# A change to a kernel

A Trainium2 kernel in Tile. Each change is traced through the code before it is run; then its result is given, and at the end why.

## The inputs

From the reference program:

~~~python
D_MODEL = 1024
BATCH = 1
SEQ = 512
DEPTH = 1
DEC_BATCH = 8
DEC_SEQ = 4
PAST_LEN = 2048
PAGE_SIZE = 128
D_ATT = D_MODEL // 2
D_SSM = D_MODEL - D_ATT
HEAD_DIM = 64
N_HEADS = D_ATT // HEAD_DIM
SSM_GROUP = 16
N_SSM_GROUPS = D_SSM // SSM_GROUP
SSM_STATE = 64
BRANCHES = ((128, 1), (512, 4), (2048, 16))
W_MAX = max(w for w, _ in BRANCHES)
N_BUCKETS = 32
MAX_DISTANCE = W_MAX
D_FF = ((8 * D_MODEL // 3 + 127) // 128) * 128
D_PLE = 256
D_IN = 3 * D_ATT + D_SSM
BLOCK_Q = 128
EPS = 1e-6
NEG = -1e30
kernel_name = 'hybrid_dilated_attn_s5_decoder_step'
_drawn_inputs = setup_inputs
def setup_inputs(seed: int = 0) -> dict:
    key = jax.random.key(seed)
    ks = iter(jax.random.split(key, 40))
    f32 = jnp.float32
    def nrm(shape, scale):
        return scale * jax.random.normal(next(ks), shape, f32)
    def gain(shape):
        return 1.0 + 0.05 * jax.random.normal(next(ks), shape, f32)
    cache_len = min(W_MAX, PAST_LEN)
    G, N, I = N_SSM_GROUPS, SSM_STATE, SSM_GROUP
    return {
        'x_prompt': nrm((BATCH, SEQ, D_MODEL), 1.0),
        'x_sample': nrm((DEC_BATCH, DEC_SEQ, D_MODEL), 1.0),
        'p_prompt': nrm((DEPTH, BATCH, SEQ, D_PLE), 1.0),
        'p_sample': nrm((DEPTH, DEC_BATCH, DEC_SEQ, D_PLE), 1.0),
        'cache_k': nrm((DEPTH, DEC_BATCH, cache_len, N_HEADS, HEAD_DIM), 1.0),
        'cache_v': nrm((DEPTH, DEC_BATCH, cache_len, N_HEADS, HEAD_DIM), 1.0),
        'state_ssm_re': nrm((DEPTH, DEC_BATCH, G, N), 0.1),
        'state_ssm_im': nrm((DEPTH, DEC_BATCH, G, N), 0.1),
        'rel_bias': nrm((N_BUCKETS, N_HEADS), 0.5),
        'w_in': nrm((DEPTH, D_MODEL, D_IN), D_MODEL ** -0.5),
        'w_out': nrm((DEPTH, D_MODEL, D_MODEL), D_MODEL ** -0.5),
        'norm_mix': gain((DEPTH, D_MODEL)),
        'norm_att_out': gain((DEPTH, D_ATT)),
        'norm_ssm_out': gain((DEPTH, D_SSM)),
        'norm_ffn': gain((DEPTH, 2, D_MODEL)),
        'ffn_w_gate': nrm((DEPTH, 2, D_MODEL, D_FF), D_MODEL ** -0.5),
        'ffn_w_up': nrm((DEPTH, 2, D_MODEL, D_FF), D_MODEL ** -0.5),
        'ffn_w_down': nrm((DEPTH, 2, D_FF, D_MODEL), D_FF ** -0.5),
        'ssm_a_re': -0.5 * jnp.exp(nrm((DEPTH, G, N), 0.02)),
        'ssm_a_im': jnp.pi * jnp.arange(N, dtype=f32)[None, None, :] + nrm((DEPTH, G, N), 0.02),
        'ssm_log_dt': jax.random.uniform(next(ks), (DEPTH, G), f32, math.log(1e-3), math.log(1e-1)),
        'ssm_b_re': nrm((DEPTH, G, N, I), (2 * I) ** -0.5),
        'ssm_b_im': nrm((DEPTH, G, N, I), (2 * I) ** -0.5),
        'ssm_c_re': nrm((DEPTH, G, I, N), (2 * N) ** -0.5),
        'ssm_c_im': nrm((DEPTH, G, I, N), (2 * N) ** -0.5),
        'ssm_d': nrm((DEPTH, D_SSM), 1.0),
        'w_glu': nrm((DEPTH, D_SSM, D_SSM), D_SSM ** -0.5),
        'b_glu': nrm((DEPTH, D_SSM), 0.01),
        'norm_ple': gain((DEPTH, D_MODEL)),
        'w_ple_gate': nrm((DEPTH, D_MODEL, D_MODEL), D_MODEL ** -0.5),
        'w_ple_proj': nrm((DEPTH, D_PLE, D_MODEL), D_PLE ** -0.5),
        'norm_final': gain((D_MODEL,)),
    }
def setup_inputs(seed=0):
    import zlib
    import numpy as np
    out = dict(_drawn_inputs(seed))
    spreads = {}
    factors = {'ssm_a_re': 17.137, 'b_glu': 24.797, 'norm_ple': 8.0}
    for name, (base, spread) in spreads.items():
        noise = np.random.default_rng([zlib.crc32(name.encode()), seed]).standard_normal(out[name].shape)
        drawn = base * np.exp(spread * noise) if base else spread * noise
        out[name] = __import__('jax').numpy.asarray(drawn.astype(out[name].dtype))
    for name, factor in factors.items():
        out[name] = (out[name] * factor).astype(out[name].dtype)
    return out
~~~

## The kernel

This version passes the check below. Parts that the changes do not touch are left out, as marked.

~~~python
import math
from contextlib import ExitStack
import numpy as np
import concourse.bass as bass
import concourse.tile as tile
from concourse import mybir
from concourse.masks import make_identity
from concourse._compat import with_exitstack
F32 = mybir.dt.float32
F32R = mybir.dt.float32r
I32 = mybir.dt.int32
AF = mybir.ActivationFunctionType
ALU = mybir.AluOpType
AX = mybir.AxisListType
P = 128
D = 1024
KB = D // P
S = 512
DB, DS = 8, 4
NS = DB * DS
NT = S + NS
HT = NT // 2
FF = 2816
FB = FF // P
DA = 512
HB = DA // P
NH, HD = 8, 64
G, N, I = 32, 64, 16
T = 8
NC = S // T
CC = NC + 2 * DB
CY = NC + DB
PAST = 2048
EPS = 1e-6
NEG = -1e30
BRANCHES = ((128, 1), (512, 4), (2048, 16))
NBUCK = 32
NFAR = 96
# ... lines 39 to 44 stand in the diff
    exact = NBUCK // 2
    ratio = np.log(np.maximum(dist, 1) / exact) / np.log(2048 / exact)
    large = np.minimum(exact + (ratio * (NBUCK - exact)).astype(np.int64), NBUCK - 1)
    return np.where(dist < exact, dist, large)
def _shape_constants():
    oh = np.zeros((NBUCK + 1, OHC), np.float32)
    def put(cols, dist, branches):
        dist = np.asarray(dist, np.int64)
        cnt = np.zeros(dist.shape, np.int64)
        for b in branches:
            w, d = BRANCHES[b]
            cnt += (dist >= 0) & (dist <= w) & (dist % d == 0)
# ... lines 57 to 67 left out
    for t in range(DS):
        put(OHB + t * P + p, P + t - p, (0,))
        bt = np.arange(NS)
# ... lines 71 to 80 left out
def decoder_step(ctx: ExitStack, tc: tile.TileContext, a: dict, o: list):
    nc = tc.nc
    V, A, PE, SP, Q = nc.vector, nc.scalar, nc.tensor, nc.sync, nc.gpsimd
    def dram(t, off, dims):
        return bass.AP(tensor=t.tensor, offset=t.offset + off, ap=dims)
    base = ctx.enter_context(tc.tile_pool(name="base", bufs=1))
    wpool = ctx.enter_context(tc.tile_pool(name="wpool", bufs=1))
    small = ctx.enter_context(tc.tile_pool(name="small", bufs=2))
    dpool = ctx.enter_context(tc.tile_pool(name="dpool", bufs=1, space=bass.MemoryType.DRAM))
    def sb(pool, shape, name, dt=F32, **kw):
        return pool.tile(shape, dt, name=name, **kw)
    qD = dpool.tile([NS, DA], F32, name="qD")
    btD = dpool.tile([NH, P, 641], F32, name="btD")
    rvD = dpool.tile([NH, 640], F32, name="rvD")
    pD = dpool.tile([8, P, 512], F32, name="pD")
    coD = dpool.tile([8, P, 576], F32, name="coD")
    mD = dpool.tile([P, G, P], F32, name="mD")
    tabD = dpool.tile([4, P, 512], F32, name="tabD")
    ident = sb(base, [P, P], "ident")
# ... lines 100 to 106 left out
    gains = sb(base, [P, 6, KB], "gains")
    x = sb(base, [P, KB, NT], "x")
    xh = [sb(base, [P, HB, NT], f"xh{i}", F32R) for i in range(2)]
    xl = [sb(base, [P, HB, NT], f"xl{i}", F32R) for i in range(2)]
# ... lines 111 to 113 left out
    bglu = sb(base, [P, HB], "bglu")
    dsk = sb(base, [P, HB], "dsk")
    bfar = sb(base, [P, NH], "bfar")
    bnear = sb(base, [P, NH], "bnear")
    bb1 = sb(base, [P, DS, NH], "bb1")
    bnew = sb(base, [NS, DB, DS, NH], "bnew")
    h0 = sb(base, [P, 2, DB, 16], "h0")
    hA = sb(base, [P, 2, DB, 16], "hA")
    r8 = sb(base, [P, 16], "r8")
    hfin = sb(base, [P, 2, 16], "hfin")
    hs = sb(base, [P, 2, DB, 16], "hs")
    wlist, wsplit = [], []
    def wplan(src, nk):
        wlist.append((src, nk))
# ... lines 128 to 134 stand in the diff
            lo = wpool.tile([P, 8, P], F32R, name="wlo", bufs=WB)
            V.tensor_tensor(lo[:, :nk, :], raw[:, :nk, :], hi[:, :nk, :].bitcast(F32), ALU.subtract)
            wsplit.append((hi, lo))
    wused = [0]
    def wtile():
        while len(wsplit) < WB - 1:
            n = len(wsplit)
            wemit()
            if len(wsplit) == n:
                break
        w = wsplit.pop(0)
        wused[0] += 1
        return w
    def wsrc(w, ncol, k0, nk, c0):
        return dram(w, k0 * P * ncol + c0, [[ncol, P], [P * ncol, nk], [1, P]])
    def mm3(ps, w, k, zh, zl, first, last):
        hi, lo = w
        for n, (wt, z) in enumerate(((hi, zh), (hi, zl), (lo, zh))):
            for h in range(2):
                PE.matmul(ps[:, h, :HT], wt[:, k, :], z[:, h * HT:(h + 1) * HT],
                          start=first and n == 0, stop=last and n == 2)
    def xk(k):
        return xh[k // HB][:, k % HB, :], xl[k // HB][:, k % HB, :]
    def v2(ap):
        return ap.rearrange("p (h n) -> p h n", h=2)
# ... lines 160 to 174 left out
    class Stat:
        def __init__(self, n):
            self.n = n
            self.acc = sb(small, [P, NT], "sacc", bufs=2)
            self.k = 0
        def add(self, src):
            if self.k == 0:
                A.activation(self.acc, src, AF.Square)
            else:
                sq = tmp()
                A.activation(sq, src, AF.Square)
                V.tensor_add(self.acc, self.acc, sq)
            self.k += 1
        def finish(self):
            pt = psm()
            for i in range(4):
                PE.matmul(pt[:, i:i + 1], self.acc[:, i * P:(i + 1) * P], ones[:, 0:1], start=True, stop=True)
            PE.matmul(pt[:NS, 4:5], self.acc[:, S:], ones[:, 0:1], start=True, stop=True)
            ms = sb(small, [P, 4, 5], "ms")
            V.memset(ms[:, 0, 4:5], 1.0)
            V.tensor_scalar(ms[:, 0, 0:4], pt[:, 0:4], 1.0 / self.n, EPS, ALU.mult, ALU.add)
            V.tensor_scalar(ms[:NS, 0, 4:5], pt[:NS, 4:5], 1.0 / self.n, EPS, ALU.mult, ALU.add)
            rsqrt_small(ms[:, 0, :], ms[:, 1, :], ms[:, 2, :], ms[:, 3, :])
            pb = psm2()
            for i in range(5):
                w = P if i < 4 else NS
                dg = sb(small, [P, P], "diag", bufs=2)
                V.tensor_scalar(dg[:w, :w], ident[:w, :w], ms[:w, 3, i:i + 1], None, ALU.mult)
                PE.matmul(flat(pb)[:, i * P:i * P + w], ones[:w, :], dg[:w, :w], start=True, stop=True)
            rb = sb(small, [P, NT], "rstd", bufs=2)
            A.copy(rb, flat(pb)[:, :NT])
            return rb
# ... lines 207 to 215 left out
    def split_gain(src, g, hi, lo):
        A.activation(hi, src, AF.Copy, scale=g)
        V.scalar_tensor_tensor(lo, src, g, hi.bitcast(F32), ALU.mult, ALU.subtract)
    def split(src, hi, lo):
        A.copy(hi, src)
        V.tensor_tensor(lo, src, hi.bitcast(F32), ALU.subtract)
    cur = {}
    def tmp():
        return cur["s2"].tile([P, NT], F32, name="s2", tag="s2")
    def s2(shape, name, dt=F32):
        return cur["s2"].tile(shape, dt, name=name, tag="s2")
    def psm(shape=None, name="sm"):
        return cur["sm"].tile(shape or [P, 512], F32, name=name, tag="sm")
    def psm2():
        return cur["acc"].tile([P, 2, 512], F32, name="acc", tag="acc")
    acc = psm2
    def phase(st, n_acc, n_sm, n_s2):
        cur["acc"] = st.enter_context(tc.tile_pool(name="psA", bufs=n_acc, space=bass.MemoryType.PSUM))
        cur["sm"] = st.enter_context(tc.tile_pool(name="psS", bufs=n_sm, space=bass.MemoryType.PSUM))
        cur["s2"] = st.enter_context(tc.tile_pool(name="tmps", bufs=n_s2))
    FG = ((0, 11), (11, 11))
    def ffn_plan(idx):
        wg, wu, wd = (a[n][0, idx] for n in ("ffn_w_gate", "ffn_w_up", "ffn_w_down"))
        for f0, nf in FG:
            for f in range(nf):
                for w in (wg, wu):
                    wplan(wsrc(w, FF, 0, KB, (f0 + f) * P), KB)
            n1 = (nf + 1) // 2
            for m in range(KB):
                for k0, nk in ((0, n1), (n1, nf - n1)):
                    wplan(wsrc(wd, D, f0 + k0, nk, m * P), nk)
    def ffn(idx, hpool, rstd, after_x, work):
        for gi, (f0, nf) in enumerate(FG):
            hh = sb(hpool, [P, nf, NT], "hh", F32R, bufs=1)
            hl = sb(hpool, [P, nf, NT], "hl", F32R, bufs=1)
            for f in range(nf):
                pg = acc()
                w = wtile()
                for k in range(KB):
                    mm3(pg, w, k, *xk(k), k == 0, k == KB - 1)
                g1 = tmp()
                V.tensor_tensor(v2(g1), pg[:, :, :HT], v2(rstd()), ALU.mult)
                A.activation(g1, g1, AF.Silu)
                pu = acc()
                w = wtile()
                for k in range(KB):
                    mm3(pu, w, k, *xk(k), k == 0, k == KB - 1)
                u1 = tmp()
                V.tensor_tensor(v2(u1), pu[:, :, :HT], v2(rstd()), ALU.mult)
                V.tensor_tensor(u1, u1, g1, ALU.mult)
                split(u1, hh[:, f, :], hl[:, f, :])
                some_copy()
                work()
            n1 = (nf + 1) // 2
            for m in range(KB):
                ps = acc()
                for k0, nk in ((0, n1), (n1, nf - n1)):
                    w = wtile()
                    for k in range(nk):
                        kk = k0 + k
                        mm3(ps, w, k, hh[:, kk, :], hl[:, kk, :], kk == 0, kk == nf - 1)
                V.scalar_tensor_tensor(v2(x[:, m, :]), ps[:, :, :HT], 0.5, v2(x[:, m, :]), ALU.mult, ALU.add)
# ... lines 278 to 281 left out
    def next_norm(gidx, st):
        def f(m):
            st.add(x[:, m, :])
            zh, zl = xk(m)
            split_gain(x[:, m, :], gains[:, gidx, m:m + 1], zh, zl)
        return f
    class Lazy:
        def __init__(self, st):
            self.st, self.v = st, None
        def __call__(self):
            if self.v is None:
                self.v = self.st.finish()
            return self.v
    ffn_plan(0)
    for m in (0, 1, 2, 3, 12, 13, 14, 15, 4, 5, 6, 7, 8, 9, 10, 11):
        wplan(wsrc(a["w_in"][0], 2048, 0, KB, m * P), KB)
    for m in range(4):
        wplan(wsrc(a["w_glu"][0], DA, 0, 4, m * P), 4)
    for half in (1, 0):
        for m in range(KB):
            wplan(wsrc(a["w_out"][0], D, 4 * half, 4, m * P), 4)
    ffn_plan(1)
    for m in range(KB):
        wplan(wsrc(a["w_ple_proj"][0], D, 0, 2, m * P), 2)
        wplan(wsrc(a["w_ple_gate"][0], D, 0, KB, m * P), KB)
    def setup(pool, s4):
        V.tensor_reduce(sel_h, ident.rearrange("p (x h) -> p h x", h=NH), AX.X, ALU.add)
        V.tensor_reduce(sel_t, ident.rearrange("p (t x) -> p t x", x=NH), AX.X, ALU.add)
        V.tensor_reduce(sel_i, ident.rearrange("p (g i) -> p i g", i=I), AX.X, ALU.add)
        oh = sb(pool, [NBUCK + 1, OHC], "oh")
        Q.dma_start(oh, a["const_oh"])
        bm = sb(pool, [NS, DB], "bm")
        Q.dma_start(bm, a["const_bm"])
        rel = sb(pool, [NBUCK + 1, NH], "rel")
        V.memset(rel, 1.0)
        Q.dma_start(rel[:NBUCK, :], a["rel_bias"])
        ps = psm()
# ... lines 319 to 332 left out
        for c0, n in ((0, 512), (512, 128)):
# ... lines 334 to 347 left out
        ps = psm()
# ... lines 349 to 392 left out
        sh, ch = col(), col()
        V.scalar_tensor_tensor(e1, zi, -1.0, zi, ALU.mult, ALU.max)
        A.activation(sh, zi, AF.Sin, scale=0.5)
        A.activation(ch, e1, AF.Sin, scale=-0.5, bias=halfpi)
        uc, us = col(), col()
# ... lines 398 to 410 left out
        def cmul(xr, xi, ar, ai, br, bi, t1, t2, neg_im=False):
# ... lines 412 to 459 left out
        for c4 in range(4):
# ... lines 461 to 487 left out
        for c4 in range(4):
# ... lines 489 to 515 left out
        for _ in range(3):
# ... lines 517 to 526 left out
        for hf in range(2):
            r_ = slice(8 * hf, 8 * hf + 8)
            tab = [s2([P, 8, NC], "tab") for _ in range(2)]
            t1, t2 = s2([P, 8, 32], "tt"), s2([P, 8, 32], "tt")
# ... lines 531 to 534 left out
            for k in (1, 2, 4, 8, 16, 32):
# ... lines 536 to 538 left out
                br, bi = (tab[i][:, :, k:k + 1].to_broadcast([P, 8, n]) for i in range(2))
# ... lines 540 to 550 left out
        t1, t2 = s2([P, DB, 16], "ht"), s2([P, DB, 16], "ht")
# ... lines 552 to 554 left out
    with ExitStack() as st:
# ... lines 556 to 564 left out
        ps = psm()
# ... lines 566 to 570 left out
        for i in range(5):
            w = P if i < 4 else NS
            for hf in range(2):
                xt = s2([P, 512], "xt")
                src = a["x_prompt"] if i < 4 else a["x_sample"]
# ... lines 576 to 579 left out
                dst = x[:, 4 * hf:4 * hf + 4, i * P:i * P + w]
                if n % 2:
                    V.tensor_copy(dst, ps[:, :, :w])
                else:
                    A.copy(dst, ps[:, :, :w])
                n += 1
        st0 = Stat(D)
        f = next_norm(0, st0)
        for m in range(KB):
            f(m)
        gen = setup(spool, None)
        def work():
            next(gen, None)
        st1 = Stat(D)
        r0 = Lazy(st0)
        ffn(0, hpool, r0, next_norm(1, st1), work)
        for _ in gen:
# ... lines 597 to 607 stand in the diff
        vt = sb(big, [P, 4, DA], "vt")
# ... lines 609 to 657 stand in the diff
                    for g in range(4):
# ... lines 659 to 679 stand in the diff
                cr, ci = tab[0][:, r_, :], tab[1][:, r_, :]
                V.tensor_tensor(t1, pss[0][:, :, :NC], cr, ALU.mult)
                V.tensor_tensor(t2, pss[1][:, :, :NC], ci, ALU.mult)
                V.tensor_tensor(gs[0][:, r_, :], t1, t2, ALU.add)
                V.tensor_tensor(t1, pss[1][:, :, :NC], cr, ALU.mult)
                V.tensor_tensor(t2, pss[0][:, :, :NC], ci, ALU.mult)
                V.tensor_tensor(gs[1][:, r_, :], t1, t2, ALU.subtract)
                for i in range(2):
# ... lines 688 to 701 stand in the diff
                V.tensor_copy(hfin[:, i, R_], H[i][:, :, NC])
                V.memset(H[i][:, :, 0], 0.0)
                V.tensor_copy(H[i][:, :, NC:CY], h0[:, i, :, R_].rearrange("p b r -> p r b"))
            yield
            for bl in range(2):
                prb = 2 * hf + bl
# ... lines 708 to 718 stand in the diff
                        PE.matmul(pss[gp][:, r, :], UC[:, 8 * bl + 2 * r + gp, 0:CY], mm[:, 2 * r + gp, :],
                                  start=True, stop=False)
                    for i in range(2):
                        for gp in range(2):
                            pr = slice(64 * gp, 64 * gp + 64)
                            PE.matmul(pss[gp][:, r, :], H[i][pr, 4 * bl + r, 0:CY], om[i][pr, r, :],
                                      start=False, stop=i == 1)
# ... lines 726 to 733 stand in the diff
                        PE.transpose(ps[:, t, :], ys[:, 4 * th + t].rearrange("c g o -> c (g o)"), ident[:CY, :CY])
                    A.copy(z[:, :S].rearrange("p (c t) -> p t c", t=T)[:, 4 * th:4 * th + 4, :], ps[:, :, :NC])
# ... lines 736 to 844 stand in the diff
                for m in range(4):
# ... lines 846 to 868 stand in the diff
            V.tensor_tensor(mx[:NFAR], mx[:NFAR], fs(0, NFAR), ALU.max)
# ... lines 870 to 876 stand in the diff
            pm = psm()
# ... lines 878 to 904 stand in the diff
                PE.matmul(po[32 * b4:32 * b4 + 32, :], sc[:, 2, b4], vb[b4], start=True, stop=False)
            for b4 in range(4):
                PE.matmul(po[32 * b4:32 * b4 + 32, :], sc[:NS, 3, b4], vs, start=False, stop=False)
            for fi_, (src, np_, pz_) in enumerate(((far, NFAR, pz0), (near, P, pz1))):
# ... lines 909 to 947 stand in the diff
        for i in range(2):
            PE.transpose(ps[:, P * (i + 1):P * (i + 2)], hs[:, i].rearrange("p b r -> p (b r)"), ident)
        so = s2([P, 3 * P], "so")
        A.copy(so[:32, :P], ps[:32, :P])
        A.copy(so[:, P:], ps[:, P:3 * P])
        for i in range(2):
            SP.dma_start(dram(o[4 + i], 0, [[P, 16], [1, P]]), so[16 * i:16 * i + 16, :P])
            SP.dma_start(dram(o[8 + i], 0, [[P, P], [1, P]]), so[:, P * (i + 1):P * (i + 2)])
    with ExitStack() as st:
        phase(st, 3, 2, 8)
        st3 = Stat(D)
        with ExitStack() as st_h:
            hpool = st_h.enter_context(tc.tile_pool(name="hpool2", bufs=1))
# ... lines 961 to 967 left out
        for i in range(5):
            w = P if i < 4 else NS
            pt = s2([P, 256], "pt")
            src = a["p_prompt"] if i < 4 else a["p_sample"]
# ... lines 972 to 982 left out
        for m in range(KB):
# ... lines 984 to 987 left out
            pg = acc()
# ... lines 989 to 1008 left out
        ms = sb(small, [P, 4, 5], "ms")
# ... lines 1010 to 1028 left out
        with tc.manual_schedule(engines=ENG):
# ... lines 1030 to 1044 left out
~~~

## The check

Each version is built for the chip and then run in the instruction-level simulator with its race detector on. The run must end, and the outputs must be finite and agree with the reference within bounds. A version can fail by a data race, a semaphore race, a deadlock, NaN or inf, wrong values, a read of memory that it has not written, or a refusal by the build. The simulator fills memory that was never written with NaN and refuses most reads of bytes that still belong to an earlier tile. Tile gives a tile its slot at its first write; tiles of one tag take their slots in the order in which the code first writes them, while other ready work may be reordered; a deadlock over slots is found when the kernel is built.

## Change 1, to the kernel above

~~~diff
--- before.py
+++ after.py
@@ -39,6 +39,7 @@
 OHF, OHN, OHB, OHW, OHP = 0, 96, 224, 736, 864
 OHC = OHP + 640
 WB = 3
+RB = 3
 TS = True
 ENG = {mybir.EngineType.SP}
 def _bucket(dist):
@@ -128,7 +129,7 @@
     def wemit():
         if len(wsplit) + wused[0] < len(wlist):
             src, nk = wlist[len(wsplit) + wused[0]]
-            raw = wpool.tile([P, 8, P], F32, name="raw", bufs=4)
+            raw = wpool.tile([P, 8, P], F32, name="raw", bufs=RB)
             SP.dma_start(raw[:, :nk, :], src)
             hi = wpool.tile([P, 8, P], F32R, name="whi", bufs=WB)
             A.copy(hi[:, :nk, :], raw[:, :nk, :])
@@ -597,11 +598,14 @@
             pass
     st2 = Stat(D)
     with ExitStack() as st:
-        phase(st, 2, 4, 12)
+        phase(st, 2, 4, 6)
         big = st.enter_context(tc.tile_pool(name="big", bufs=1))
         s4p = st.enter_context(tc.tile_pool(name="s4p", bufs=6))
         f5p = st.enter_context(tc.tile_pool(name="f5p", bufs=2))
+        sp5 = st.enter_context(tc.tile_pool(name="sp5", bufs=7))
         s4 = lambda shape, name: s4p.tile(shape, F32, name=name, tag="s4")
+        kq = s4
+        s5 = lambda shape, name: sp5.tile(shape, F32, name=name, tag="s5")
         rstd = Lazy(st1)
         qT = sb(big, [P, HB, NT], "qT")
         kT = sb(big, [P, HB, NT], "kT")
@@ -609,49 +613,62 @@
         vs = sb(big, [NS, DA], "vs")
         qbd = sb(big, [P, HB, DB, 8], "qbd")
         V.memset(qbd, 0.0)
-        def proj(m):
+        f2 = lambda t: t.rearrange("p a b -> p (a b)")
+        def proj():
             ps = acc()
             w = wtile()
             for k in range(KB):
                 mm3(ps, w, k, *xk(k), k == 0, k == KB - 1)
             return ps
-        for m in range(4):
-            ps = proj(m)
+        def cmul_(xr, xi, ar, ai, br, bi, t1, t2):
+            V.tensor_tensor(t1, ar, br, ALU.mult)
+            V.tensor_tensor(t2, ai, bi, ALU.mult)
+            V.tensor_tensor(xr, t1, t2, ALU.subtract)
+            V.tensor_tensor(t1, ar, bi, ALU.mult)
+            V.tensor_tensor(t2, ai, br, ALU.mult)
+            V.tensor_tensor(xi, t1, t2, ALU.add)
+        def q_tile(m):
+            ps = proj()
             V.scalar_tensor_tensor(v2(qT[:, m, :]), ps[:, :, :HT], 0.125, v2(rstd()), ALU.mult, ALU.mult)
-        pq = psm([NS, 512])
-        for m in range(4):
-            PE.transpose(pq[:, m * P:(m + 1) * P], qT[:, m, S:], ident)
-        qs = s2([NS, 512], "qs")
-        A.copy(qs, pq)
-        SP.dma_start(qD, qs)
-        for e in range(2):
-            pr = slice(64 * e, 64 * e + 64)
-            A.copy(qbd[pr, :, :, 4 * e:4 * e + 4], qT[pr, :, S:].rearrange("p m (b t) -> p m b t", b=DB))
+        def q_rows():
+            pq = psm([NS, 512])
+            for m in range(4):
+                PE.transpose(pq[:, m * P:(m + 1) * P], qT[:, m, S:], ident)
+            qs = s2([NS, 512], "qs")
+            A.copy(qs, pq)
+            Q.dma_start(qD, qs)
+            for e in range(2):
+                pr = slice(64 * e, 64 * e + 64)
+                A.copy(qbd[pr, :, :, 4 * e:4 * e + 4], qT[pr, :, S:].rearrange("p m (b t) -> p m b t", b=DB))
+        us = {}
         zt = {}
+        def u_tile(hf, bl):
+            if bl == 0:
+                u = us[hf] = f5p.tile([P, 2, T, CC], F32, name="u", tag="u")
+                V.memset(u[:, :, 4:8, NC:CY], 0.0)
+                V.memset(u[:, :, 0:4, CY:], 0.0)
+            ps = proj()
+            ub = us[hf][:, bl]
+            for h in range(2):
+                n0, n1 = h * HT, min((h + 1) * HT, S)
+                V.tensor_tensor(ub[:, :, n0 // T:n1 // T].rearrange("p s c -> p c s"),
+                                ps[:, h, :n1 - n0].rearrange("p (c s) -> p c s", s=T),
+                                rstd()[:, n0:n1].rearrange("p (c s) -> p c s", s=T), ALU.mult)
+            for s0, c0 in ((0, NC), (4, CY)):
+                V.tensor_tensor(ub[:, s0:s0 + 4, c0:c0 + DB].rearrange("p s c -> p c s"),
+                                ps[:, 1, S - HT:HT].rearrange("p (c s) -> p c s", s=DS),
+                                rstd()[:, S:].rearrange("p (c s) -> p c s", s=DS), ALU.mult)
         def s5_half(hf):
-            u = f5p.tile([P, 2, T, CC], F32, name="u", tag="u")
-            V.memset(u[:, :, 4:8, NC:CY], 0.0)
-            V.memset(u[:, :, 0:4, CY:], 0.0)
-            for bl in range(2):
-                ps = proj(12 + 2 * hf + bl)
-                ub = u[:, bl]
-                for h in range(2):
-                    n0, n1 = h * HT, min((h + 1) * HT, S)
-                    V.tensor_tensor(ub[:, :, n0 // T:n1 // T].rearrange("p s c -> p c s"),
-                                    ps[:, h, :n1 - n0].rearrange("p (c s) -> p c s", s=T),
-                                    rstd()[:, n0:n1].rearrange("p (c s) -> p c s", s=T), ALU.mult)
-                for s0, c0 in ((0, NC), (4, CY)):
-                    V.tensor_tensor(ub[:, s0:s0 + 4, c0:c0 + DB].rearrange("p s c -> p c s"),
-                                    ps[:, 1, S - HT:HT].rearrange("p (c s) -> p c s", s=DS),
-                                    rstd()[:, S:].rearrange("p (c s) -> p c s", s=DS), ALU.mult)
-            yield
             UC = f5p.tile([P, 16, CC], F32, name="UC", tag="UC")
+            tab = [s5([P, 8, NC], "tab") for _ in range(2)]
+            for i in range(2):
+                Q.dma_start(f2(tab[i]), tabD[2 * hf + i])
             for bl in range(2):
                 U = s4([CC, 8, T, I], "U")
                 for sh in range(2):
                     ps = psm([CC, 4, P])
                     for kk in range(4):
-                        PE.transpose(ps[:, kk, :], u[:, bl, 7 - (4 * sh + kk), :], ident)
+                        PE.transpose(ps[:, kk, :], us[hf][:, bl, 7 - (4 * sh + kk), :], ident)
                     A.copy(U[:, :, 4 * sh:4 * sh + 4, :], ps.rearrange("c k (g i) -> c g k i", i=I))
                 for gh in range(2):
                     ps = psm([P, 4, CC])
@@ -659,21 +676,18 @@
                         PE.transpose(ps[:, g, :], U[:, 4 * gh + g].rearrange("c k i -> c (k i)"), ident[:CC, :CC])
                     A.copy(UC[:, 8 * bl + 4 * gh:8 * bl + 4 * gh + 4, :], ps)
                 yield
-            tab = [s2([P, 8, NC], "tab") for _ in range(2)]
-            for i in range(2):
-                SP.dma_start(tab[i].rearrange("p a b -> p (a b)"), tabD[2 * hf + i])
-            gs = [s2([P, 8, NC], "gs") for _ in range(2)]
+            gs = [s5([P, 8, NC], "gs") for _ in range(2)]
             for qd in range(2):
                 c4 = 2 * hf + qd
-                pc = [s2([P, 4, 2, N], "pc") for _ in range(2)]
                 pss = []
                 for i in range(2):
-                    SP.dma_start(pc[i].rearrange("p a b c -> p (a b c)"), pD[2 * c4 + i])
+                    pc = s5([P, 4, 2, N], "pc")
+                    Q.dma_start(pc.rearrange("p a b c -> p (a b c)"), pD[2 * c4 + i])
                     ps = psm([P, 4, CC])
                     pss.append(ps)
                     for r in range(4):
                         for gp in range(2):
-                            PE.matmul(ps[64 * gp:64 * gp + 64, r, :], pc[i][:, r, gp, :],
+                            PE.matmul(ps[64 * gp:64 * gp + 64, r, :], pc[:, r, gp, :],
                                       UC[:, 8 * qd + 2 * r + gp, :], start=True, stop=True)
                 r_ = slice(4 * qd, 4 * qd + 4)
                 t1, t2 = s2([P, 4, NC], "rt"), s2([P, 4, NC], "rt")
@@ -688,14 +702,13 @@
                     V.tensor_tensor(hs[:, i, :, 4 * c4:4 * c4 + 4], pss[i][:, :, CY:].rearrange("p r b -> p b r"),
                                     hA[:, i, :, 4 * c4:4 * c4 + 4], ALU.add)
                 yield
-            dk = s2([P, 8, NC], "dk")
+            dk = s5([P, 8, NC], "dk")
             R_ = slice(8 * hf, 8 * hf + 8)
             V.tensor_copy(dk, r8[:, R_][:, :, None].to_broadcast([P, 8, NC]))
             V.memset(dk[:, :, 0], 0.0)
-            f2 = lambda t: t.rearrange("p a b -> p (a b)")
             for i in range(2):
                 V.tensor_tensor_scan(f2(gs[i]), f2(dk), f2(gs[i]), 0.0, ALU.mult, ALU.add)
-            H = [s2([P, 8, CY + 2], "H") for _ in range(2)]
+            H = [s5([P, 8, CY + 2], "H") for _ in range(2)]
             t1, t2 = s2([P, 8, NC], "rt"), s2([P, 8, NC], "rt")
             cmul_(H[0][:, :, 1:NC + 1], H[1][:, :, 1:NC + 1], gs[0], gs[1], tab[0], tab[1], t1, t2)
             for i in range(2):
@@ -708,11 +721,11 @@
                 ys = s4([CY, T, 8, I], "ys")
                 om = []
                 for i in range(2):
-                    t_ = s2([P, 4, T * I], "om")
-                    SP.dma_start(t_, coD[2 * prb + i].rearrange("p (r l) -> p r l", r=4)[:, :, I:])
+                    t_ = s5([P, 4, T * I], "om")
+                    Q.dma_start(t_, coD[2 * prb + i].rearrange("p (r l) -> p r l", r=4)[:, :, I:])
                     om.append(t_)
                 mm = s4([P, 8, P], "mm")
-                SP.dma_start(mm.rearrange("p g o -> p (g o)"), dram(mD, prb * 8 * P, [[G * P, P], [1, 8 * P]]))
+                Q.dma_start(f2(mm), dram(mD, prb * 8 * P, [[G * P, P], [1, 8 * P]]))
                 pss = [psm([CY, 4, P]) for _ in range(2)]
                 for r in range(4):
                     for gp in range(2):
@@ -726,8 +739,9 @@
                 for gp in range(2):
                     A.activation(ys.rearrange("c t (r g) o -> c g r t o", g=2)[:, gp],
                                  pss[gp].rearrange("c r (t o) -> c r t o", o=I), AF.Gelu_apprx_tanh)
-                z = s2([P, NT], "z")
-                zt[prb] = z
+                if bl == 0:
+                    zt[hf] = f5p.tile([P, 2, NT], F32, name="z", tag="u")
+                z = zt[hf][:, bl, :]
                 for th in range(2):
                     ps = psm([P, 4, CY])
                     for t in range(4):
@@ -736,109 +750,101 @@
                     if th == 0:
                         A.copy(z[:, S:].rearrange("p (b t) -> p t b", t=DS), ps[:, :, NC:])
                 yield
-        def cmul_(xr, xi, ar, ai, br, bi, t1, t2):
-            V.tensor_tensor(t1, ar, br, ALU.mult)
-            V.tensor_tensor(t2, ai, bi, ALU.mult)
-            V.tensor_tensor(xr, t1, t2, ALU.subtract)
-            V.tensor_tensor(t1, ar, bi, ALU.mult)
-            V.tensor_tensor(t2, ai, br, ALU.mult)
-            V.tensor_tensor(xi, t1, t2, ALU.add)
-        gA, gB = s5_half(0), s5_half(1)
-        next(gA)
-        next(gB)
-        for _ in gA:
-            pass
-        def rows_out(get, dst, keep):
-            for i in range(5):
-                w = P if i < 4 else NS
-                ps = psm([P, 512])
-                for m in range(4):
-                    PE.transpose(ps[:w, m * P:(m + 1) * P], get(m)[:, i * P:i * P + w], ident)
-                t_ = keep(i)
-                A.copy(t_, ps[:w, :])
-                if i < 4:
-                    SP.dma_start(dram(dst[0], i * P * DA, [[DA, w], [1, DA]]), t_)
-                else:
-                    SP.dma_start(dram(dst[1], 2044 * DA, [[PAST * DA, DB], [DA, DS], [1, DA]]), t_)
-        for m in range(4):
-            ps = proj(4 + m)
+        scs = [sb(big, [P, 4, 4, 32], f"sc{i}") for i in range(2)]
+        def k_tile(m):
+            ps = proj()
             V.tensor_tensor(v2(kT[:, m, :]), ps[:, :, :HT], v2(rstd()), ALU.mult)
-        rows_out(lambda m: kT[:, m, :], (o[2], o[6]), lambda i: s2([P if i < 4 else NS, 512], "ko"))
-        for _ in gB:
-            pass
-        vT = []
-        for m in range(4):
-            ps = proj(8 + m)
+        def rows(src, dst):
+            ps = psm([P, 4, P])
+            for i in range(4):
+                PE.transpose(ps[:, i, :], src[:, i * P:(i + 1) * P], ident)
+            A.copy(dst, ps)
+        def k_rows(m):
+            t_ = s2([P, 4, P], "ko")
+            rows(kT[:, m, :], t_)
+            SP.dma_start(dram(o[2], m * P, [[DA, P], [P * DA, 4], [1, P]]), t_)
+            if m == 3:
+                ps = psm([NS, 512])
+                for j in range(4):
+                    PE.transpose(ps[:, j * P:(j + 1) * P], kT[:, j, S:], ident)
+                t_ = s2([NS, 512], "ks")
+                A.copy(t_, ps)
+                SP.dma_start(dram(o[6], 2044 * DA, [[PAST * DA, DB], [DA, DS], [1, DA]]), t_)
+                for gr in range(2):
+                    pw = [psm([NS, 4, 16], "pw") for _ in range(2)]
+                    for h in range(NH):
+                        pr = slice(64 * (h % 2), 64 * (h % 2) + 64)
+                        PE.matmul(pw[h % 2][:, h // 2, :], kT[pr, h // 2, S:], qT[pr, h // 2, S + 16 * gr:S + 16 * gr + 16],
+                                  start=True, stop=True)
+                    for e in range(2):
+                        V.tensor_tensor(scs[gr][:NS, 3].rearrange("p b (t h) -> p (b t) h", h=NH)[:, :, e::2],
+                                        pw[e].rearrange("p h t -> p t h"),
+                                        bnew[:, 4 * gr:4 * gr + 4].rearrange("p b t h -> p (b t) h")[:, :, e::2], ALU.add)
+        def v_tile(m):
+            ps = proj()
             t_ = tmp()
             V.tensor_tensor(v2(t_), ps[:, :, :HT], v2(rstd()), ALU.mult)
-            vT.append(t_)
-        rows_out(lambda m: vT[m], (o[3], o[7]), lambda i: vt[:, i, :] if i < 4 else vs)
-        ssm_st = Stat(DA)
-        for kb in range(4):
-            split(zt[kb], xh[0][:, kb, :], xl[0][:, kb, :])
-        for m in range(4):
-            ps = acc()
-            w = wtile()
-            for k in range(4):
-                mm3(ps, w, k, xh[0][:, k, :], xl[0][:, k, :], k == 0, k == 3)
-            sg = tmp()
-            A.activation(v2(sg), ps[:, :, :HT], AF.Sigmoid, bias=bglu[:, m:m + 1])
-            V.tensor_tensor(sg, sg, zt[m], ALU.mult)
-            ssm_st.add(sg)
-            split_gain(sg, gains[:, 4, 4 + m:5 + m], xh[1][:, m, :], xl[1][:, m, :])
-        att = [s2([P, NT], "att") for _ in range(4)]
-        for hp in range(4):
-            po = psm([P, 512], "po")
-            bt = []
-            for e in range(2):
-                t_ = s2([P, 512], "bt")
-                SP.dma_start(t_, dram(btD, (2 * hp + e) * P * 641 + 127, [[640, P], [1, 512]]))
-                bt.append(t_)
-            for i in range(4):
-                w = (i + 1) * P
-                pts = []
+            rows(t_, vt[:, :, m * P:(m + 1) * P])
+            ps = psm([NS, P])
+            PE.transpose(ps, t_[:, S:], ident)
+            A.copy(vs[:, m * P:(m + 1) * P], ps)
+            if m == 3:
+                SP.dma_start(dram(o[3], 0, [[DA, P], [P * DA, 4], [1, DA]]), vt)
+                SP.dma_start(dram(o[7], 2044 * DA, [[PAST * DA, DB], [DA, DS], [1, DA]]), vs)
+        att = qT
+        def attention():
+            for hp in range(4):
+                bt = []
                 for e in range(2):
-                    pr = slice(64 * e, 64 * e + 64)
-                    ps = psm()
-                    PE.matmul(ps[:, :w], qT[pr, hp, i * P:(i + 1) * P], kT[pr, hp, 0:w], start=True, stop=True)
-                    L = s2([P, 512], "L")
-                    mn = sb(small, [P, 4], "mn", bufs=4)
-                    V.tensor_tensor_reduce(L[:, :w], ps[:, :w], bt[e][:, 512 - w:], -1.0, 3e38, ALU.add, ALU.min,
-                                           mn[:, 0:1])
-                    A.activation(L[:, :w], L[:, :w], AF.Exp, scale=-1.0, bias=mn[:, 0:1], accum_out=mn[:, 1:2])
-                    V.reciprocal(mn[:, 2:3], mn[:, 1:2])
-                    V.tensor_scalar(L[:, :w], L[:, :w], mn[:, 2:3], None, ALU.mult)
-                    ps = psm()
+                    t_ = s5([P, 512], "bt")
+                    Q.dma_start(t_, dram(btD, (2 * hp + e) * P * 641 + 127, [[640, P], [1, 512]]))
+                    bt.append(t_)
+                for i in range(4):
+                    w = (i + 1) * P
+                    pts = []
+                    for e in range(2):
+                        pr = slice(64 * e, 64 * e + 64)
+                        ps = psm()
+                        PE.matmul(ps[:, :w], qT[pr, hp, i * P:(i + 1) * P], kT[pr, hp, 0:w], start=True, stop=True)
+                        L = s5([P, 512], "L")
+                        mn = sb(small, [P, 4], "mn", bufs=4)
+                        V.tensor_tensor_reduce(L[:, :w], ps[:, :w], bt[e][:, 512 - w:], -1.0, 3e38, ALU.add, ALU.min,
+                                               mn[:, 0:1])
+                        A.activation(L[:, :w], L[:, :w], AF.Exp, scale=-1.0, bias=mn[:, 0:1], accum_out=mn[:, 1:2])
+                        V.reciprocal(mn[:, 2:3], mn[:, 1:2])
+                        V.tensor_scalar(L[:, :w], L[:, :w], mn[:, 2:3], None, ALU.mult)
+                        ps = psm()
+                        for j in range(i + 1):
+                            PE.transpose(ps[:, j * P:(j + 1) * P], L[:, j * P:(j + 1) * P], ident)
+                        pt = s5([P, 512], "pt")
+                        A.copy(pt[:, :w], ps[:, :w])
+                        pts.append(pt)
+                    po = psm([P, P], "po")
                     for j in range(i + 1):
-                        PE.transpose(ps[:, j * P:(j + 1) * P], L[:, j * P:(j + 1) * P], ident)
-                    pt = s2([P, 512], "pt")
-                    A.copy(pt[:, :w], ps[:, :w])
-                    pts.append(pt)
-                for j in range(i + 1):
-                    for e in range(2):
-                        h = 2 * hp + e
-                        PE.matmul(po[64 * e:64 * e + 64, i * P:(i + 1) * P], vt[:, j, h * HD:(h + 1) * HD],
-                                  pts[e][:, j * P:(j + 1) * P], start=j == 0, stop=j == i)
-            A.copy(att[hp][:, :S], po)
+                        for e in range(2):
+                            h = 2 * hp + e
+                            PE.matmul(po[64 * e:64 * e + 64, :], vt[:, j, h * HD:(h + 1) * HD],
+                                      pts[e][:, j * P:(j + 1) * P], start=j == 0, stop=j == i)
+                    A.copy(att[:, hp, i * P:(i + 1) * P], po)
+                    yield
         ck, cv = a["cache_k"], a["cache_v"]
         def far(src, b, j0, n=2):
             return dram(src, (b * PAST + j0) * DA, [[16 * DA, NFAR], [1, n * DA]])
         def near(src, b, j0, n=2):
             return dram(src, (b * PAST + 1536 + j0) * DA, [[4 * DA, P], [1, n * DA]])
-        for gr in range(2):
-            sc = s2([P, 4, 4, 32], "sc")
-            pb1 = psm([P, 4, NH, DS], "pb1")
-            for b4 in range(4):
-                b = 4 * gr + b4
+        def sample_scores():
+            for b in range(DB):
+                sc, b4 = scs[b // 4], b % 4
                 for jh in range(2):
-                    qb = s4([P, 2 * DA], "qb")
-                    SP.dma_start(qb, dram(qD, (b * DS + 2 * jh) * DA, [[0, P], [1, 2 * DA]]))
+                    qb = kq([P, 2 * DA], "qb")
+                    Q.dma_start(qb, dram(qD, (b * DS + 2 * jh) * DA, [[0, P], [1, 2 * DA]]))
                     for fi_, (src, np_) in enumerate(((far, NFAR), (near, P))):
-                        kk = s4([P, 2 * DA], "kk")
+                        kk = kq([P, 2 * DA], "kk")
                         SP.dma_start(kk[:np_, :], src(ck, b, 2 * jh))
                         V.tensor_tensor(kk[:np_, :], kk[:np_, :], qb[:np_, :], ALU.mult)
                         V.tensor_reduce(sc[:np_, fi_, b4, 16 * jh:16 * jh + 16],
                                         kk[:np_, :].rearrange("p (x d) -> p x d", d=HD), AX.X, ALU.add)
+                    yield
                 kb1 = s2([P, 512], "kb1")
                 SP.dma_start(kb1, dram(ck, (b * PAST + 1920) * DA, [[DA, P], [1, DA]]))
                 ps = psm()
@@ -846,23 +852,17 @@
                     PE.transpose(ps[:, m * P:(m + 1) * P], kb1[:, m * P:(m + 1) * P], ident)
                 kt1 = s2([P, 4, P], "kt1")
                 A.copy(kt1, ps.rearrange("p (m k) -> p m k", m=4))
+                pb1 = psm([P, NH, DS], "pb1")
                 for m in range(4):
-                    PE.matmul(pb1[:, b4, 2 * m:2 * m + 2, :], kt1[:, m, :], qbd[:, m, b, :], start=True, stop=True)
-            pw = [psm([NS, 4, 16], "pw") for _ in range(2)]
-            for h in range(NH):
-                pr = slice(64 * (h % 2), 64 * (h % 2) + 64)
-                PE.matmul(pw[h % 2][:, h // 2, :], kT[pr, h // 2, S:], qT[pr, h // 2, S + 16 * gr:S + 16 * gr + 16],
-                          start=True, stop=True)
+                    PE.matmul(pb1[:, 2 * m:2 * m + 2, :], kt1[:, m, :], qbd[:, m, b, :], start=True, stop=True)
+                V.tensor_tensor(sc[:, 2, b4].rearrange("p (t h) -> p t h", h=NH), pb1.rearrange("p h t -> p t h"),
+                                bb1, ALU.add)
+        def sample_out(gr):
+            sc = scs[gr]
             s3 = lambda i, n=P: sc[:n, i].rearrange("p b (t h) -> p (b t) h", h=NH)
             bq = lambda t, n: t[:n, None, :].to_broadcast([n, 16, NH])
             V.tensor_tensor(s3(0, NFAR), s3(0, NFAR), bq(bfar, NFAR), ALU.add)
             V.tensor_tensor(s3(1), s3(1), bq(bnear, P), ALU.add)
-            for b4 in range(4):
-                V.tensor_tensor(sc[:, 2, b4].rearrange("p (t h) -> p t h", h=NH), pb1[:, b4].rearrange("p h t -> p t h"),
-                                bb1, ALU.add)
-            for e in range(2):
-                V.tensor_tensor(s3(3, NS)[:, :, e::2], pw[e].rearrange("p h t -> p t h"),
-                                bnew[:, 4 * gr:4 * gr + 4].rearrange("p b t h -> p (b t) h")[:, :, e::2], ALU.add)
             fs = lambda i, n=P: sc[:n, i].rearrange("p b x -> p (b x)")
             mx = s2([P, P], "mx")
             V.tensor_tensor(mx, fs(1), fs(2), ALU.max)
@@ -870,7 +870,7 @@
             V.tensor_tensor(mx[:NS], mx[:NS], fs(3, NS), ALU.max)
             ps = psm()
             PE.transpose(ps[:, :P], mx, ident)
-            m1 = sb(small, [P, 4], "mn", bufs=4)
+            m1 = sb(small, [P, 4], "m1", bufs=2)
             V.tensor_reduce(m1[:, 0:1], ps[:, :P], AX.X, ALU.max)
             dg = sb(small, [P, P], "diag", bufs=2)
             V.tensor_scalar(dg, ident, m1[:, 0:1], None, ALU.mult)
@@ -878,27 +878,29 @@
             PE.matmul(pm[:, :P], ones, dg, start=True, stop=True)
             for i, n_ in ((0, NFAR), (1, P), (2, P), (3, NS)):
                 V.tensor_tensor(fs(i, n_), fs(i, n_), pm[:n_, :P], ALU.subtract)
+            yield
             pz0 = s4([P, 4, 160], "pz0")
             pz1 = s4([P, 4, 160], "pz1")
             V.memset(pz0, 0.0)
             V.memset(pz1, 0.0)
             dv = lambda t, n: t[:n].rearrange("p b (t x) -> p b t x", x=40)[:, :, :, 0:8]
-            A.activation(dv(pz0, NFAR), sc[:NFAR, 0].rearrange("p b (t h) -> p b t h", h=NH), AF.Exp)
-            A.activation(dv(pz1, P), sc[:, 1].rearrange("p b (t h) -> p b t h", h=NH), AF.Exp)
+            s4v = lambda i, n=P: sc[:n, i].rearrange("p b (t h) -> p b t h", h=NH)
+            A.activation(dv(pz0, NFAR), s4v(0, NFAR), AF.Exp)
+            A.activation(dv(pz1, P), s4v(1), AF.Exp)
             A.activation(fs(2), fs(2), AF.Exp)
             A.activation(fs(3, NS), fs(3, NS), AF.Exp)
             su = s2([P, 4, 4, 8], "su")
-            s4v = lambda i, n=P: sc[:n, i].rearrange("p b (t h) -> p b t h", h=NH)
             V.tensor_tensor(su, s4v(2), dv(pz1, P), ALU.add)
             V.tensor_tensor(su[:NFAR], su[:NFAR], dv(pz0, NFAR), ALU.add)
             V.tensor_tensor(su[:NS], su[:NS], s4v(3, NS), ALU.add)
             ps = psm()
             PE.matmul(ps[:, 0:1], su.rearrange("p b t h -> p (b t h)"), ones[:, 0:1], start=True, stop=True)
             V.reciprocal(m1[:, 1:2], ps[:, 0:1])
+            yield
             po = psm([P, 512], "po")
             vb = []
             for b4 in range(4):
-                t_ = s2([P, 512], "vb")
+                t_ = kq([P, 512], "vb")
                 SP.dma_start(t_, dram(cv, ((4 * gr + b4) * PAST + 1920) * DA, [[DA, P], [1, DA]]))
                 vb.append(t_)
             for b4 in range(4):
@@ -909,39 +911,91 @@
                 for jh in range(2):
                     vv = []
                     for b4 in range(4):
-                        t_ = s4([P, 2, DA], "vv")
-                        SP.dma_start(t_[:np_].rearrange("p a b -> p (a b)"), src(cv, 4 * gr + b4, 2 * jh))
+                        t_ = kq([P, 2, DA], "vv")
+                        SP.dma_start(f2(t_[:np_]), src(cv, 4 * gr + b4, 2 * jh))
                         vv.append(t_)
                     for j in range(2):
                         for b4 in range(4):
                             c = 32 * (2 * jh + j)
                             PE.matmul(po[32 * b4:32 * b4 + 32, :], pz_[:np_, b4, c:c + 32], vv[b4][:np_, j, :],
                                       start=False, stop=fi_ == 1 and jh == 1 and j == 1)
+                    yield
             rv = s2([P, NH, HD], "rvv")
             V.scalar_tensor_tensor(rv, po.rearrange("p (h d) -> p h d", d=HD), m1[:, 1:2],
                                    sel_h[:, :, None].to_broadcast([P, NH, HD]), ALU.mult, ALU.mult)
             pf = psm([P, 4, 16], "pf")
             for m in range(4):
                 PE.matmul(pf[:, m, :], rv[:, 2 * m:2 * m + 2, :].rearrange("p h d -> p (h d)"), sel_t, start=True, stop=True)
-            for m in range(4):
-                V.tensor_copy(att[m][:, S + 16 * gr:S + 16 * gr + 16], pf[:, m, :])
-        rs_s = ssm_st.finish()
+            V.tensor_copy(att[:, :, S + 16 * gr:S + 16 * gr + 16], pf)
+            yield
+        ssm_st = Stat(DA)
+        def z_split(kb):
+            split(zt[kb // 2][:, kb % 2, :], xh[0][:, kb, :], xl[0][:, kb, :])
+        def glu(m):
+            ps = acc()
+            w = wtile()
+            for k in range(4):
+                mm3(ps, w, k, xh[0][:, k, :], xl[0][:, k, :], k == 0, k == 3)
+            sg = tmp()
+            A.activation(v2(sg), ps[:, :, :HT], AF.Sigmoid, bias=bglu[:, m:m + 1])
+            V.tensor_tensor(sg, sg, zt[m // 2][:, m % 2, :], ALU.mult)
+            ssm_st.add(sg)
+            split_gain(sg, gains[:, 4, 4 + m:5 + m], xh[1][:, m, :], xl[1][:, m, :])
+        rs = {}
+        def out_tile(half, m):
+            ps = acc()
+            w = wtile()
+            for k in range(4):
+                mm3(ps, w, k, xh[half][:, k, :], xl[half][:, k, :], k == 0, k == 3)
+            t_ = tmp()
+            V.tensor_tensor(v2(t_), ps[:, :, :HT], v2(rs[half]()), ALU.mult)
+            V.tensor_tensor(x[:, m, :], x[:, m, :], t_, ALU.add)
+        def run(*gens):
+            for g_ in gens:
+                next(g_, None)
+        SQ, SA, SB, AT = sample_scores(), s5_half(0), s5_half(1), attention()
+        OG = [sample_out(0), sample_out(1)]
+        for m in range(4):
+            q_tile(m)
+        q_rows()
+        u_tile(0, 0)
+        u_tile(0, 1)
+        run(SQ)
+        run(SA, SA)
+        u_tile(1, 0)
+        run(SQ, SA)
+        u_tile(1, 1)
+        run(SQ, SA)
+        run(SB, SB)
+        for m in range(4):
+            k_tile(m)
+            k_rows(m)
+            run(SQ, SA, SB)
+        for m in range(4):
+            v_tile(m)
+            run(SQ, SQ, SA, SB)
+        for m in range(4):
+            z_split(m)
+        for m in range(4):
+            glu(m)
+            run(AT, SQ)
+        rs[1] = Lazy(ssm_st)
+        for m in range(KB):
+            out_tile(1, m)
+            run(AT, SQ, AT, OG[0])
+        for _ in SQ:
+            pass
+        for g_ in (AT, OG[0], OG[1]):
+            for _ in g_:
+                pass
         att_st = Stat(DA)
         for m in range(4):
-            att_st.add(att[m])
-            split_gain(att[m], gains[:, 4, m:m + 1], xh[0][:, m, :], xl[0][:, m, :])
-        rs_a = Lazy(att_st)
-        for half, rs in ((1, lambda: rs_s), (0, rs_a)):
-            for m in range(KB):
-                ps = acc()
-                w = wtile()
-                for k in range(4):
-                    mm3(ps, w, k, xh[half][:, k, :], xl[half][:, k, :], k == 0, k == 3)
-                t_ = tmp()
-                V.tensor_tensor(v2(t_), ps[:, :, :HT], v2(rs()), ALU.mult)
-                V.tensor_tensor(x[:, m, :], x[:, m, :], t_, ALU.add)
+            att_st.add(att[:, m, :])
+            split_gain(att[:, m, :], gains[:, 4, m:m + 1], xh[0][:, m, :], xl[0][:, m, :])
+        rs[0] = Lazy(att_st)
         f = next_norm(2, st2)
         for m in range(KB):
+            out_tile(0, m)
             f(m)
         ps = psm()
         PE.transpose(ps[:32, :P], hfin.rearrange("p i r -> p (i r)"), ident)
~~~

### Trace

1. Hunks in order.
- `RB = 3`; `raw` goes from 4 slots to 3.
- `phase(st, 2, 4, 6)`: tag `s2` goes from 12 slots to 6. New pool `sp5` has 7 slots under the single tag `s5`. `kq` is an alias of `s4` (6 slots).
- `proj`, `cmul_`, `f2` are redefined earlier. Q, K, U and V projections become functions. `qD` is stored and loaded on `Q` instead of `SP`.
- `s5_half` loses its U part. `tab`, `gs`, `pc`, `dk`, `H` and `om` move to `s5`. `z` moves to tag `u` of `f5p` (2 slots).
- K and V rows are written per column block. `scs` are two permanent tiles. The new-token scores go into `scs[gr][:NS, 3]` in `k_rows(3)`.
- Attention becomes a generator with `bt`, `L`, `pt` in `s5`, and `att = qT`.
- `sample_scores` and `sample_out` are generators with `qb`, `kk`, `vb`, `vv` in `s4`; `m1` gets its own tag.
- A driver interleaves them through `run`.

2. Are the weights still taken in plan order? The plan gives w_in blocks 0-3, 12-15, 4-7, 8-11, then w_glu, then w_out half 1 and half 0. The driver runs `q_tile` four times, `u_tile` (0,0), (0,1), (1,0), (1,1), then K, V, glu, `out_tile(1, m)`, `out_tile(0, m)`. The order agrees. With `RB = 3`, each `raw` tile is last read by the subtraction in its own `wemit`, so fewer slots only slow the stream.

3. Space. The largest printed tile now in `s2` is `[P, NT]` at 2176 bytes, so 6 slots are 13056 bytes. Before, `H` at 8*74*4 = 2368 bytes made 12 slots 28416. The new `sp5` is 7*2368 = 16576. `raw` gives back 4096 and the two `scs` take 2*2048. Net growth is about 1.2 KiB. The full total cannot be formed from the printed lines, and the growth is small.

4. Tag `u`. `us[0]` and `us[1]` take both slots. `zt[0]` is first written in the sixth segment of SA, while the last read of `us[0]` is in SA's second. `zt[1]` is first written in SB's sixth segment, after `us[1]` was read in SB's second. `z` is 4352 bytes and fits in the 5120 of `u`. No cycle here.

5. Segments of `s5_half`, counted by its yields:
- 1: UC, `tab` x2, bl=0.
- 2: bl=1.
- 3: qd=0, with `pc` x2 and the first writes of `gs` x2.
- 4: qd=1, `pc` x2.
- 5: `dk`, the scans, `H` x2.
- 6: bl=0, `om` x2.
- 7: bl=1, `om` x2.
- 8: the end.

`tab` and `gs` are last read in segment 5, by `cmul_(H[0]..., gs[0], gs[1], tab[0], tab[1], t1, t2)`. `H` is read through segment 7.

6. The driver order is `run(SA, SA)` = SA1, SA2; two `run(SQ, SA)` = SA3, SA4; `run(SB, SB)` = SB1, SB2. Then the K loop gives m=0: SA5, SB3; m=1: SA6, SB4; m=2: SA7, SB5; m=3: SA8, SB6. The V loop gives SB7 and SB8. Do seven `s5` slots carry this?

7. Count the live `s5` tiles.
- After SA1: tabA, 2.
- SA3: a `pc` is read by its matmuls before the next `pc` is written. Afterwards tabA 2 + gsA 2 = 4. SA4 ends the same way.
- SB1: tabB makes 6.
- SA5: `dk` is the seventh. The scans are its last readers, so `H[0]` may take its slot, 7 again. `H[1]` is first written by the last line of `cmul_`, after the last reads of gsA and tabA, so four slots are free by then. After SA5: tabB 2 + HA 2 = 4.
- SB3: one `pc` at a time, then gsB 2. After SB3: tabB 2 + HA 2 + gsB 2 = 6.

So far the count touches 7 and never passes it.

8. SA6 at m=1. The loop is `for i in range(2): t_ = s5([P, 4, T * I], "om")`, `Q.dma_start(t_, ...)`, `om.append(t_)`. `om[0]` takes the seventh slot. `om[1]` needs an eighth. Who could free one?
- `om[0]` is read by `PE.matmul(... om[i][pr, r, :], start=False, stop=i == 1)`. For r=0 the i=1 matmul needs `om[1]`, and the i=0 matmuls of r=1..3 still read `om[0]` after it. That PSUM group is also in tensor-queue order, so `om[0]` stays.
- HA is read by those same matmuls and again in SA7.
- gsB is written in SB4 and last read in SB5; tabB is read in SB4 and SB5.

Could SB4 and SB5 be pulled ahead by the scheduler? SB4's work needs `pc` tiles of the same tag `s5`, whose first writes come after `om[1]` in code order, so they queue behind it. SB5's `dk` and `H` do too. Thus `om[1]` waits for a release that only work behind `om[1]` can bring. The cycle is closed and does not depend on timing.

9. Could the two `om` tiles be held elsewhere, or tabB be dead already? The lambda gives every one of them `tag="s5"`. SB3 has loaded and used only `tab[..][:, r_, :]` for qd=0; qd=1 reads the other half of the same tile. Both remain live.

10. Remaining places. `s4` holds `pz0`, `pz1` plus four `vb` or four `vv`: 6 of 6. SQ needs 17 nexts and gets 15 by the end of the V loop and 19 after glu, so it is over before OG[0] starts; 6 suffices. In attention, `s5` holds `bt` 2, `pt` 2 and one `L`: 5. PSUM `sm` has OG's `po` plus at most two or three short tiles, within 4. `att = qT` overwrites column block i of `hp` after its own score reads; later i reads other columns, and the tracker orders the accesses. The `scs` rows [:NS, 3] are written before `sample_out`. `Q` carries the `qD` store and loads, and the dependency through the DRAM tile is tracked, so nothing rests on queue order.

11. Weighing. One fault was found: eight simultaneously needed tiles in a tag of seven, at the second `om` of SA's sixth segment with SB's third already issued. It holds on every schedule, and slot assignment happens when the kernel is built, before any value is computed. The forecast is a slot deadlock reported by the build.

Verdict before the run: it deadlocks (chance of passing: 4 in 100).

### Result

The version deadlocked.

~~~text
DeadlockException: Deadlock detected!
Tile ms_8415 (needed by I-8416, InstMemset from kernel.py::195) is waiting for a slot of tag 'ms' (without tag= or offset=, a tile's tag is its name) of pool 'small' (bufs=2); all of that tag's slots are held by ms_7025, ms_8014.
Tile om_5815 (needed by I-5816, InstDMACopy from kernel.py::725) is waiting for a slot of tag 's5' of pool 'sp5' (bufs=7); all of that tag's slots are held by H_5673, H_5674, gs_5689, gs_5690, om_5813, tab_5540, tab_5541.
If the tiles on a line above must be live at the same time, raise bufs= for their tag or give some of them another tag.
  line 1096, in kernel: run_tile(nc, args, outs)
  line 1082, in run_tile: with tile.TileContext(nc, schedule_with_timeline_sim=TS) as tc:
~~~

## Trying a fix

Step 8 found it: `om_5815` needs an eighth slot of `s5` (bufs=7), held by `H_5673`/`H_5674`, `gs_5689`/`gs_5690`, `tab_5540`/`tab_5541` and `om_5813`. The `ms_8415` line is downstream. The K loop's `run(SQ, SA, SB)` is at fault; delaying SB3 past SA7 needs no space.

~~~diff
--- before.py
+++ after.py
@@ -971,5 +971,7 @@
             k_tile(m)
             k_rows(m)
-            run(SQ, SA, SB)
+            run(SQ, SA)
+            if m > 1:
+                run(SB)
         for m in range(4):
             v_tile(m)
@@ -997,4 +999,5 @@
         for m in range(KB):
             out_tile(0, m)
+        for m in range(KB):
             f(m)
         ps = psm()
~~~

SA6 and SA7 now hold `H` 2, `om` 2 and tabB 2: six. SA5 still peaks at seven; SB8 falls at the last V step, before `z_split`. A second fault the deadlock hid is mended too: `f(0)` overwrote `xh[0][:, 0, :]`, which `out_tile(0, 1)` still reads, giving wrong values. All eight `out_tile(0, m)` now precede `f`. Space is unchanged; an unseen slot cycle remains a risk. Chance of passing: 85 in 100.

The patched version passed the check.

The run confirms that the two edits together give a version that builds and agrees with the reference; it was not run on a chip. The later third segment of SB cures the cycle. It gives up the overlap of SB with the first two K tiles, and the interleaving of `f(m)` with `out_tile(0, m)`. No run tested the second edit alone; the wrong values rest on the printed code. An eighth `s5` slot would be another place, at 2368 bytes, untested.

## Why change 1 failed

The deciding rule comes from the stated check: tiles of one tag are first written in code order. A wait for a slot is therefore fatal when each holder's release needs, directly or through other work, the waiting tile itself or a tile whose first write stands behind it in that tag. Here `H` and the first `om` need the second `om` itself; `gs` and `tab` need the tiles behind it. Before the change, `for _ in gA` ran half 0 to its end before half 1 went past its first `yield`, and the tiles shared twelve `s2` slots.

The second fault is an order of values, not of slots. `f(0)` writes `xk(0)`, which is `xh[0][:, 0, :]` and `xl[0][:, 0, :]`. These are also operands of `out_tile(0, 1)` and the later tiles. The dependency tracking keeps the written order, so those matmuls would read blocks of the gain-scaled new `x` in place of blocks of the attention half. Nothing would stall or race; the numbers alone would be wrong. Before the change, every output tile stood ahead of the loop over `f(m)`.

On a chip. The build stops while the instructions are being ordered, so no program exists and nothing reaches a chip.

The trace in hindsight. Step 8 decided it, on step 7's count of live tiles, and both hold. The message lists `om_5813` among the holders, as step 8 said. Step 9's words that SB3 "has loaded" only the first half of `tab` are wrong: both tiles are loaded whole in SB's first segment. SB3 only reads the first half, and the step's conclusion that `tab` is still live holds. Step 10's PSUM figure, "at most two or three short tiles", was an estimate rather than a count; the patched version builds with four slots. The trace did not foresee the `ms_8415` line, which is gone once the cycle is. It also missed a fault: step 2 checked the order of the weights up to `out_tile(0, m)`, but no step asked what `f(m)`, now in the same loop, overwrites. Step 11's "One fault was found" is therefore one short by the printed code, though the verdict was right.

To carry over. When generators that share one slot tag are interleaved, add up the live tiles of all of them at each driver turn, including tiles kept across a `yield`, and check whether the next first write can get a slot from work that neither needs the waiting tile nor queues behind it in that tag. When two loops are merged, check too that no iteration overwrites what a later one still reads.
